# A change to a kernel

A Trainium2 kernel in raw Bass. Each change is traced through the code before it is run; then its result is given, and at the end why.

## The inputs

From the reference program:

~~~python
D_MODEL = 1024
BATCH = 1
SEQ = 1024
DEPTH = 1
N_MEM = 256
DN_HEADS = 4
DN_HEAD_DIM = 128
DN_CONV = 4
DN_CHUNK = 64
SA_HEADS = 4
SA_HEAD_DIM = 64
SA_KV_RANK = 128
IDX_HEADS = 8
IDX_DIM = 64
IDX_TOPK_MAX = 256
QBLOCK = 128
MEM_HEADS = 4
MEM_HEAD_DIM = 64
DN_WIDTH = DN_HEADS * DN_HEAD_DIM
SA_WIDTH = SA_HEADS * SA_HEAD_DIM
MEM_WIDTH = MEM_HEADS * MEM_HEAD_DIM
MIX_WIDTH = DN_WIDTH + SA_WIDTH + MEM_WIDTH
IN_SPLITS = (
    DN_WIDTH, DN_WIDTH, DN_WIDTH, DN_WIDTH, DN_HEADS, DN_HEADS,
    SA_WIDTH, SA_KV_RANK, SA_WIDTH, IDX_HEADS * IDX_DIM, IDX_DIM, IDX_HEADS,
    MEM_WIDTH, MEM_WIDTH,
)
IN_WIDTH = sum(IN_SPLITS)
DEEPNORM_ALPHA = (2.0 * DEPTH) ** 0.25
DEEPNORM_BETA = (8.0 * DEPTH) ** -0.25
LN_EPS = 1e-5
RMS_EPS = 1e-6
kernel_name = 'hybrid_deltanet_dsa_memory_deepnorm'
_drawn_inputs = setup_inputs
def setup_inputs(seed: int = 0) -> dict:
    key = jax.random.key(seed)
    ks = jax.random.split(key, 14)
    nrm = jax.random.normal
    x = nrm(ks[0], (BATCH, SEQ, D_MODEL), jnp.float32)
    mem = nrm(ks[1], (BATCH, N_MEM, D_MODEL), jnp.float32)
    w_in = nrm(ks[2], (DEPTH, D_MODEL, IN_WIDTH), jnp.float32) * D_MODEL ** -0.5
    v0 = 2 * DN_WIDTH
    w_in = w_in.at[:, :, v0:v0 + DN_WIDTH].multiply(DEEPNORM_BETA)
    conv_w = nrm(ks[3], (DEPTH, DN_CONV, 3 * DN_WIDTH), jnp.float32) * DN_CONV ** -0.5
    dn_a_log = jnp.log(jax.random.uniform(ks[4], (DEPTH, DN_HEADS), jnp.float32, 1.0, 16.0))
    dt = jnp.exp(jax.random.uniform(ks[5], (DEPTH, DN_HEADS), jnp.float32,
                                    float(np.log(1e-3)), float(np.log(1e-1))))
    dn_dt_bias = dt + jnp.log(-jnp.expm1(-dt))
    dn_norm_w = 1.0 + 0.02 * nrm(ks[6], (DEPTH, DN_HEAD_DIM), jnp.float32)
    kv_norm_w = 1.0 + 0.02 * nrm(ks[7], (DEPTH, SA_KV_RANK), jnp.float32)
    w_uk = nrm(ks[8], (DEPTH, SA_HEADS, SA_KV_RANK, SA_HEAD_DIM), jnp.float32) * SA_KV_RANK ** -0.5
    w_uv = nrm(ks[9], (DEPTH, SA_HEADS, SA_KV_RANK, SA_HEAD_DIM), jnp.float32) * (SA_KV_RANK ** -0.5 * DEEPNORM_BETA)
    w_mem_kv = nrm(ks[10], (DEPTH, D_MODEL, 2 * MEM_WIDTH), jnp.float32) * D_MODEL ** -0.5
    w_mem_kv = w_mem_kv.at[:, :, MEM_WIDTH:].multiply(DEEPNORM_BETA)
    w_out = nrm(ks[11], (DEPTH, MIX_WIDTH, D_MODEL), jnp.float32) * (MIX_WIDTH ** -0.5 * DEEPNORM_BETA)
    ln_g = 1.0 + 0.02 * nrm(ks[12], (DEPTH, D_MODEL), jnp.float32)
    ln_b = 0.02 * nrm(ks[13], (DEPTH, D_MODEL), jnp.float32)
    return {'x': x, 'mem': mem, 'w_in': w_in, 'conv_w': conv_w, 'dn_a_log': dn_a_log,
            'dn_dt_bias': dn_dt_bias, 'dn_norm_w': dn_norm_w, 'kv_norm_w': kv_norm_w,
            'w_uk': w_uk, 'w_uv': w_uv, 'w_mem_kv': w_mem_kv, 'w_out': w_out,
            'ln_g': ln_g, 'ln_b': ln_b}
def setup_inputs(seed=0):
    import zlib
    import numpy as np
    out = dict(_drawn_inputs(seed))
    spreads = {}
    factors = {'mem': 6.608,
     'dn_a_log': 2.915,
     'dn_norm_w': 59.472,
     'kv_norm_w': 26.665,
     'w_uk': 2.796,
     'w_mem_kv': 5.886,
     'ln_g': 8.359,
     'ln_b': 7.939}
    for name, (base, spread) in spreads.items():
        noise = np.random.default_rng([zlib.crc32(name.encode()), seed]).standard_normal(out[name].shape)
        drawn = base * np.exp(spread * noise) if base else spread * noise
        out[name] = __import__('jax').numpy.asarray(drawn.astype(out[name].dtype))
    for name, factor in factors.items():
        out[name] = (out[name] * factor).astype(out[name].dtype)
    return out
~~~

## The kernel

This version passes the check below. Parts that the changes do not touch are left out, as marked.

~~~python
from contextlib import ExitStack
import numpy as np
import concourse.bass as bass
from concourse import mybir
P = 128
SEQ, DM = 1024, 1024
NB = SEQ // P
KT = DM // P
NMEM = 256
DNH, DND = 4, 128
SAH, SAD, RANK = 4, 64, 128
IXH, IXD = 8, 64
# ... lines 13 to 21 left out
SLOPES = [2.0 ** (-8.0 * (i + 1) / SAH) for i in range(SAH)]
# ... lines 23 to 27 left out
NLEV = 7
# ... lines 29 to 34 left out
N_SIDE = 12
STAGED_MEM = ("kmT", "vm")
N_SLOTS = 3
BLOCK_ORDER = (3, 4, 2, 5, 1, 6, 0, 7)
SELECT_ORDER = (3, 4, 2, 5, 6, 7)
PLACE = {b: n for n, b in enumerate(BLOCK_ORDER)}
XS_W = SAH * (SEQ + P)
MIXT_AT = 10240
# ... lines 43 to 50 left out
C_ID, C_TRI, C_NEG, C_CAUS, C_ONE, C_LEV, C_KT = 0, 128, 256, 384, 512, 640, 640 + (NLEV - LEV0) * 128
C_BIT = C_KT + SEQ
C_ALL = C_BIT + 32
def shape_constants():
# ... lines 55 to 61 left out
    for i in range(LEV0, NLEV):
        s = 1 << i
        at = C_LEV + (i - LEV0) * P
        c[:, at:at + P] = (p // (2 * s) == f // (2 * s)) & (p % (2 * s) < s) & (f % (2 * s) >= s)
# ... lines 66 to 68 left out
def idx_chunks(b):
    w = (b + 1) * P
    return [(0, w)] if w <= 512 else [(0, w // 2), (w // 2, w)]
def score_at(b):
    return sum((i + 1) * P for i in range(2, b))
# ... lines 74 to 79 stand in the diff
    add = plan.append
    selection = [[("count", it, b) for b in group] for it in range(FLOAT_BITS) for group in COUNT_GROUPS]
    selection += [[("reach", 7), ("reach", 2)], [("reach", 6), ("reach", 3)], [("reach", 5), ("reach", 4), ("threshold",)]]
# ... lines 83 to 87 left out
    def select(n=1):
        done = 0
        while selection and done < n and not due:
# ... lines 91 to 124 left out
    def part_of(h, part, second=(), fourth=()):
        units = [[("proj", h, part, t, s)] for t in range(2) for s in range(4)]
        units[1] = [*second, *units[1]]
        units[3] = [*fourth, *units[3]]
# ... lines 129 to 137 left out
    side = [[("side", g, t, s)] for g in range(N_SIDE) for t in range(2) for s in range(4)]
# ... lines 139 to 146 left out
    for unit in first_work:
# ... lines 148 to 150 left out
    first_block = BLOCK_ORDER[0]
    def woven(steps, todo):
        whole, at, n_units = sum(s for s in steps if not isinstance(s, tuple)), 0, len(todo)
# ... lines 154 to 168 left out
    def scores(b, h):
        return [("sc", b, h, c) for c in range(len(idx_chunks(b)))]
    def pair(kind, h, *rest):
        return [(kind, h, a, *rest) for a in range(2)]
    def keys_in(h):
        return [*pair("tok", h, 1), ("ksum", h)]
    def keys_scaled(h):
        return [*pair("GB", h), ("KB", h, 0)], [("KB", h, 1)]
    def product(h):
        return [*pair("U", h), ("diag_out", h)]
    ahead = [*keys_in(0), 1, ("knorm", 0), 1, *sum(keys_scaled(0), []), 1, 1, *pair("KBT", 0), 1, 1, *product(0), *[1] * 6, ("base", 0), *[1] * 6, ("diag_back", 0), 2]
    woven(ahead, [[("silu", 0, 0)], *value_part(0, side[:N_SIDE_AHEAD])])
    side = side[N_SIDE_AHEAD:]
    for h in range(DNH):
        more = h + 1 < DNH
        after = h + 1
        steps = [*pair("At", h), *pair("tok", h, 0), ("diag_load", h), 1, 1, *pair("tok", h, 2), 1, 1]
        for s in range(LEV0, NLEV):
            steps += [*pair("M", h, s), 1.5, 1.5]
            if not more and s < NLEV - 1:
                steps += [("cT", s - LEV0)]
            if s == NLEV - 1 and more:
# ... lines 191 to 202 stand in the diff
            if more or b < N_LAST_FILLED:
                if not more:
                    steps += [[("q_first",)], [("kh", 0, 0)], [("kh", 0, 1)], [("kh", 1, 0)], [("kh", 1, 1), ("qsplit", first_block), ("qsplit", BLOCK_ORDER[1])]][b]
                steps += [("scanV", h, b), 1.2, ("scanS", h, b), 1]
            else:
                n = b - N_LAST_FILLED
                steps += [("scanV", h, b), *scores(first_block, n), ("scanS", h, b), *(scores(first_block, 3) if b == NB - 1 else [])]
        if more:
            work, side = head(after, side[:16]), side[16:]
# ... lines 212 to 230 stand in the diff
    update()
# ... lines 232 to 265 stand in the diff
    assert all(plan.index(("silu", h, 1)) < plan.index(("tok", h, 0, 1)) for h in range(DNH))
    return with_splits(plan)
def group_of(e):
# ... lines 269 to 271 left out
    if k == "proj":
        return f"{'qkv'[e[2]]}{e[1]}"
    if k == "side":
        return f"side{e[1]}"
    return {"kiT": "ki", "kmT": "mk", "vm": "mv", "ckvT": "ckv"}.get(k)
def group_order(plan):
# ... lines 278 to 293 stand in the diff
           "KBT": "L", "U": "L", "At": "D", "M": "D", "XY": "D", "nw": "D", "sc": "L",
           "msc": "A", "mixT": "A", "pT": "A", "mpT": "A", "lat": "O", "o": "O"}
def tiles_of(e):
    k = e[0]
    if k == "proj":
        return [("P", ("proj", *e[1:4]))] if e[4] == 0 else []
    if k == "side":
        return [("P", e[:3])] if e[3] == 0 else []
    if k == "lat":
        return [("O", ("lat", e[1]))] if e[2] == 0 else []
# ... lines 304 to 312 left out
def group_columns():
    side = [OFF["qs"], OFF["qs"] + P, OFF["qm"], OFF["qm"] + P, *[OFF["za"] + i * P for i in range(4)],
# ... lines 315 to 318 left out
        for part in "qkv":
            table[f"{part}{i}"] = [(OFF[part + "a"] + P * i, P)]
    for i, at in enumerate(side):
# ... lines 322 to 324 left out
ROW_OF = {name: i for i, name in enumerate(group_columns())}
def build(nc, x, x_t, mem_t, w_groups, conv_t, dn_a_log, dn_dt_bias, dn_norm_w, kv_norm_w, wuk_r, w_uv, wmem_t, wout_t,
          ln_g, ln_b, consts, side_q, side_z, side_mem, side_o, diag_u, diag_x, diag_y, out, plan=None):
    plan = plan or make_plan()
    ctx = ExitStack()
    with ctx:
# ... lines 331 to 358 left out
        mix_hi = over("mix_hi", 2 * KT * (DM + P) + 8 * P + SEQ + 4 * NMEM, DM, F32R)
# ... lines 360 to 374 left out
        mix_lo = nc.alloc_sbuf_tensor_at("mix_lo", [P, DM], F32R, offset=nc.sbuf_base + 4 * MIXT_AT)
        arena = sb("arena", 24 * 512)
# ... lines 377 to 385 left out
        misc = sb("misc", 64)
# ... lines 387 to 436 left out
        def av(at, n):
            return arena[:, at:at + n]
        def xs_of(b):
            at = 0 if PLACE[b] % 2 else XS_W - SAH * (b + 1) * P
# ... lines 441 to 452 left out
        mp = av(7168, 1024)
        mpT = [av(8192 + i * 512, 512) for i in range(2)]
        mix = av(9216, 1024)
        mixT = [av(MIXT_AT + i * 512, 512) for i in range(2)]
        yres = av(11264, 1024)
        lng, lnb = qkvT[:, 0:1024], qkvT[:, 1024:2048]
        xres = qkvT[:, 2048:3072]
# ... lines 460 to 463 left out
        css, crs = misc[:, 0:8], misc[:, 8:16]
        n_low, n_half, t_sign, n_off, bit_kept, bits, bits_tried, candidate, t_high, t_low = (
            sel[:, i * N_SEL:(i + 1) * N_SEL] for i in range(10))
# ... lines 467 to 473 stand in the diff
        pools = {"P": (0, 1), "L": (2, 3), "D": (4, 5, 6, 7), "A": (4, 5, 6), "O": (0,), "Y": (1, 7)}
        banks = [ctx.enter_context(nc.psum_tensor(f"bank{i}", [P, 512], F32)) for i in range(8)]
        filled_sem = [sem(f"filled{i}") for i in range(8)]
        released_sem = [sem(f"released{i}") for i in range(8)]
        bank_of, use_of, count, uses = {}, {}, {k: 0 for k in pools}, [0] * 8
        for e in plan:
# ... lines 480 to 487 left out
        def vacated(key):
            return released_sem[bank_of[key]], use_of[key] - 1
        def first(key):
            return use_of[key] == 1
        def filled(key):
            return filled_sem[bank_of[key]], use_of[key]
        def released(key):
            return released_sem[bank_of[key]], use_of[key]
# ... lines 496 to 509 left out
        mem_max_ready = sem("mem_max_ready")
# ... lines 511 to 518 left out
        keys_scaled = sem("keys_scaled")
# ... lines 520 to 532 left out
        exps_ready = sem("exps_ready")
# ... lines 534 to 540 left out
        weights_hi_ready = sem("weights_hi_ready")
        weights_split = sem("weights_split")
        mix_hi_ready = sem("mix_hi_ready")
        mix_split = sem("mix_split")
# ... lines 545 to 547 left out
        order = {}
        seen = {}
# ... lines 550 to 552 left out
        groups = group_order(plan)
# ... lines 554 to 586 left out
        xr_sem = sem("xres_loaded")
        ln_sem = sem("lnrows_loaded")
        st_sem = sem("stored")
# ... lines 590 to 595 left out
        def raw(name):
            at, n = 2048 * (place_of[name] % N_SLOTS), 256 if name in ("mk", "mv") else P
            return ring[:, at:at + KT * n].rearrange("p (k n) -> p k n", k=KT)
        def w_lo(name):
            at = 2048 * (place_of[name] % N_SLOTS)
            return ring_r[:, at:at + 1024].rearrange("p (k n) -> p k n", k=KT)
        def w_hi(name):
            at = 2048 * (place_of[name] % N_SLOTS) + 1024
# ... lines 604 to 609 left out
        def _(sp):
            xv = x.rearrange("a (b p) c -> (a b) p c", p=P)
            ov = out.rearrange("a (b p) c -> (a b) p c", p=P)
# ... lines 613 to 652 left out
            for e in plan:
# ... lines 654 to 695 left out
                if e == ("q_first",):
                    sp.wait_ge(*filled(("XY", DNH - 1, 0, NLEV - 1)))
                    sp.wait_ge(side_stored, 16 * (1 + max(n for e_, n in staged_at.items() if e_[0] == "side" and e_[1] < 4)))
# ... lines 699 to 705 left out
            def load_outputs(n):
                sp.dma_start(mix[:, 0:DNW], side_o[BLOCK_ORDER[n]]).then_inc(o_back, 16)
            sp.wait_ge(*filled(last_use[groups[-1]]))
# ... lines 709 to 711 left out
            for i in range(2):
                half = slice(i * 512, (i + 1) * 512)
# ... lines 714 to 719 left out
            load_outputs(0)
            for part in range(3):
                sp.wait_ge(*filled(("tok", DNH - 1, 1, part)))
# ... lines 723 to 744 stand in the diff
        @block.tensor
        def _(pe):
            def group(dst, pairs):
# ... lines 748 to 760 left out
            for e in plan:
                k = e[0]
                if k in ("kiT", "qiT", "ckvT"):
                    t = e[-1]
                    if t == 0:
                        pe.wait_ge(weights_split, order["split", group_of(e)])
                    if not first(e):
                        pe.wait_ge(*vacated(e))
                    for c in range(KT):
                        if k == "kiT" or k == "qiT" and t == 1:
                            pe.wait_ge(x_split, order["x", t, c])
                        last = project(ps(e)[:, :], group_of(e), t, (c,))
                    last.then_inc(fill_of(e), 1)
                elif k == "smallT":
# ... lines 775 to 777 left out
                    if not first(e):
                        pe.wait_ge(*vacated(e))
# ... lines 780 to 822 left out
                    pe.wait_ge(loaded_sem[place_of["mk"] % N_SLOTS], load_need["mk"])
# ... lines 824 to 831 left out
                    pe.wait_ge(loaded_sem[place_of["mv"] % N_SLOTS], load_need["mv"])
# ... lines 833 to 852 left out
                elif k == "proj":
                    h, part, t, s = e[1:]
# ... lines 855 to 863 left out
                elif k == "tok":
                    h, a, part = e[1:]
# ... lines 866 to 1010 left out
                elif k == "mpT":
                    b, i = e[1:]
                    pe.wait_ge(*released(("msc", b, 0)))
                    pe.wait_ge(*released(("msc", b, 1)))
                    if not first(e):
                        pe.wait_ge(*vacated(e))
# ... lines 1017 to 1019 left out
                elif k == "o":
                    b = e[1]
                    pe.wait_ge(*released(("lat", b)))
                    if not first(e):
                        pe.wait_ge(*vacated(e))
                    for h in range(SAH):
                        nc.tensor.matmul(ps(e)[:, h * 64:(h + 1) * 64], latT[:, h * P:(h + 1) * P], wuv[:, h * 64:(h + 1) * 64], start=True, stop=True)
                    pe.wait_ge(*released(("mpT", b, 0)))
                    pe.wait_ge(*released(("mpT", b, 1)))
# ... lines 1029 to 1032 left out
                elif k == "mixT":
                    b, i = e[1:]
                    if i == 0:
                        pe.wait_ge(deltanet_scaled, PLACE[b] + 1)
                    else:
                        pe.wait_ge(*released(("o", b)))
                    if not first(e):
                        pe.wait_ge(*vacated(e))
                    for c in range(4):
                        last = tp(ps(e)[:, c * P:(c + 1) * P], mix[:, (4 * i + c) * P:(4 * i + c + 1) * P])
                    last.then_inc(fill_of(e), 1)
                elif k == "y":
                    b, i, s = e[1:]
# ... lines 1046 to 1056 stand in the diff
                        nc.tensor.matmul(ps(key)[:, :], mh, wout_hi[:, c, half], start=(c == 0), stop=False)
                        nc.tensor.matmul(ps(key)[:, :], mh, wout_lo[:, c, half], start=False, stop=False)
                        last = nc.tensor.matmul(ps(key)[:, :], ml, wout_hi[:, c, half], start=False, stop=(c == KT - 1))
                    if s == 3:
                        last.then_inc(fill_of(key), 1)
        @block.vector
        def _(dve):
            v = nc.vector
            dve_chain = ctx.enter_context(nc.semaphore("dve_chain"))
            steps = [0]
            def link(ins):
                steps[0] += 1
                ins.then_inc(dve_chain, 1)
                dve.wait_ge(dve_chain, steps[0])
# ... lines 1071 to 1080 left out
            def conv_tap(h, part, t, j):
                y = part_all(h, part)[:, t, :]
                at = 3 - j
# ... lines 1084 to 1110 left out
            for e in plan:
                k = e[0]
                if k == "x":
# ... lines 1114 to 1122 stand in the diff
                    v.tensor_copy(sm[:, :, P:P + 16], ps(e)[:, 0:NB * 16].rearrange("p (b c) -> p b c", b=NB)).then_inc(release_of(e), 1)
                elif k == "cTok":
                    dve.wait_ge(*filled(e))
# ... lines 1126 to 1129 left out
                elif k == "kiT":
                    cols = slice(e[1] * 512, (e[1] + 1) * 512)
                    dve.wait_ge(key_hi_ready, order[e])
                    v.tensor_tensor(klo[0:IXD, cols], ps(e)[0:IXD, :], khi[0:IXD, cols].bitcast(F32), ALU.subtract)
                    v.tensor_tensor(klo[IXD:P, cols], ps(e)[0:IXD, :], khi[0:IXD, cols].bitcast(F32), ALU.subtract)
                    v.tensor_copy(ki_raw[IXD:N_KI, cols], ps(e)[IXD:N_KI, :]).then_inc(release_of(e), 1)
                elif k == "qiT":
                    m, t = e[1:]
                    dve.wait_ge(query_hi_ready, order[e])
# ... lines 1139 to 1147 left out
                elif k == "idx":
# ... lines 1149 to 1151 left out
                    at = score_at(b)
# ... lines 1153 to 1165 left out
                elif k == "update":
# ... lines 1167 to 1175 left out
                    else:
# ... lines 1177 to 1184 left out
                        if bit == 0:
                            low, carry, up = bit_kept.bitcast(U32), n_off.bitcast(U32), bits_tried.bitcast(U32)
# ... lines 1187 to 1199 left out
                elif k == "reach":
# ... lines 1201 to 1203 left out
                    link(v.tensor_scalar(picked_above[:, 0:w], score[:, score_at(b):score_at(b + 1)], t_high[:, one], 0.0, ALU.is_ge, ALU.add,
                                         accum_out=n_low[:, one]))
# ... lines 1206 to 1247 left out
                elif k == "conv":
                    h, part, t = e[1:]
# ... lines 1250 to 1287 left out
                elif k == "tok" and e[3] == 2:
                    h, a, part = e[1:]
# ... lines 1290 to 1362 left out
                elif k == "sc":
# ... lines 1364 to 1371 left out
                    if c == len(idx_chunks(b)) - 1:
# ... lines 1373 to 1375 left out
                        v.tensor_scalar(nmx[:, h:h + 1], mxp[:, 2 * h:2 * h + 1], -SLOPES[h], None, ALU.mult).then_inc(head_max_ready, 1)
                elif k == "msc":
                    b, i = e[1:]
                    dve.wait_ge(*filled(e))
                    link(v.tensor_reduce(mmx[:, 2 * i:2 * i + 2], ps(e)[:, :].rearrange("p (h n) -> p h n", h=2), AX, ALU.max))
                    v.tensor_scalar(mmx[:, 2 * i:2 * i + 2], mmx[:, 2 * i:2 * i + 2], -0.125, None, ALU.mult).then_inc(mem_max_ready, 1)
                elif k == "pT" and e[2] % 2:
                    dve.wait_ge(*filled(e))
                    v.tensor_copy(pTb[(order[e] - 1) % 3], ps(e)[:, :]).then_inc(release_of(e), 1)
                elif k == "mpT" and e[2] == 1:
                    dve.wait_ge(*filled(e))
                    v.tensor_copy(mpT[1], ps(e)[:, :]).then_inc(release_of(e), 1)
                elif k == "rinv":
                    b = e[1]
                    dve.wait_ge(exps_ready, SAH * (PLACE[b] + 1))
                    dve.wait_ge(*released(("msc", b, 0)))
# ... lines 1392 to 1407 stand in the diff
                    dve.wait_ge(gates_back[PLACE[b] % 2], 16 * (PLACE[b] // 2 + 1))
                    gate = zgT[:, PLACE[b] % 2, 4 * i:4 * i + 4, :]
                    if i == 0:
                        v.scalar_tensor_tensor(quad(mixT[0]), quad(ps(e)[:, :]), nrmw, gate, ALU.mult, ALU.mult).then_inc(release_of(e), 1)
                    else:
                        v.tensor_tensor(quad(mixT[1]), quad(ps(e)[:, :]), gate, ALU.mult).then_inc(release_of(e), 1)
                elif k == "y" and e[3] == 3:
                    b, i = e[1:3]
                    e = e[:3]
                    if i == 0:
                        dve.wait_ge(xr_sem, 16 * (PLACE[b] + 1))
                        if PLACE[b]:
                            dve.wait_ge(st_sem, 16 * PLACE[b])
                    dve.wait_ge(*filled(e))
                    yh = yres[:, i * 512:(i + 1) * 512]
                    v.scalar_tensor_tensor(yh, xres[:, i * 512:(i + 1) * 512], ALPHA, ps(e)[:, :], ALU.mult, ALU.add).then_inc(release_of(e), 1)
                    dve.wait_ge(*released(e))
                    link(v.bn_stats(bst[:, 6 * i:6 * i + 6], yh))
                    if i == 1:
                        v.bn_aggr(mv, bst).then_inc(ln_stats_ready, 1)
                elif k == "ln":
                    b = e[1]
                    dve.wait_ge(ln_rstd_refined, PLACE[b] + 1)
                    v.tensor_scalar(yres, yres, mv[:, 0:1], rstd, ALU.subtract, ALU.mult).then_inc(ln_scaled, 1)
                    if b == BLOCK_ORDER[-1]:
# ... lines 1433 to 1435 left out
                        v.tensor_tensor(yres, yres, lnb, ALU.add).then_inc(row_finished, 1)
        @block.scalar
        def _(act):
            sc = nc.scalar
            act_chain = ctx.enter_context(nc.semaphore("act_chain"))
            steps = [0]
            def link(ins):
                steps[0] += 1
                ins.then_inc(act_chain, 1)
                act.wait_ge(act_chain, steps[0])
            def copy(dst, src, scale=1.0):
                return sc.activation(dst, src, ACT.Copy, scale=scale)
            def square_output(h, b):
# ... lines 1449 to 1451 left out
                sc.activation(junk[:, :], o_head[:, b, :], ACT.Square,
                              accum_out=s_oss[:, b * 4 + h:b * 4 + h + 1]).then_inc(output_squares_ready, 1)
            silu_loaded = [False]
            def exp_ln_table():
                if silu_loaded[0]:
                    sc.preload_act_table_set("natural_log_exp_and_others")
                    silu_loaded[0] = False
            sc.preload_act_table_set("natural_log_exp_and_others")
            act.wait_ge(small_constants_set, 1)
            for e in plan:
# ... lines 1462 to 1468 stand in the diff
                    act.wait_ge(x_sem[t * KT // 2 + c // 2], 16)
                    copy(x_hi[:, t, c, :], x_raw[:, t, c, :]).then_inc(x_hi_ready, 1)
                elif k == "split":
                    name = e[1]
                    if name[:3] == "out":
                        act.wait_ge(w_sem[int(name[3:]) // 4], 16)
                        copy(out_piece(wout_hi, name), out_piece(wout, name)).then_inc(weights_hi_ready, 1)
                    else:
                        act.wait_ge(loaded_sem[place_of[name] % N_SLOTS], load_need[name])
                        copy(w_hi(name), raw(name)).then_inc(weights_hi_ready, 1)
                elif k == "kiT":
                    act.wait_ge(*filled(e))
                    for odd in range(2):
                        last = copy(khi[IXD * odd:IXD * odd + IXD, e[1] * 512:(e[1] + 1) * 512], ps(e)[0:IXD, :])
                    last.then_inc(key_hi_ready, 1)
                elif k == "ckvT":
                    act.wait_ge(*filled(e))
                    copy(ckv_raw[:, e[1] * 512:(e[1] + 1) * 512], ps(e)[:, :]).then_inc(release_of(e), 1)
# ... lines 1487 to 1492 left out
                elif k == "side" and e[1] >= 4 and e[3] == 3:
# ... lines 1494 to 1496 left out
                    sc.activation(stage[:, :], ps(key)[:, :], ACT.Silu).then_inc(release_of(key), 1)
                elif k in STAGED_MEM:
# ... lines 1499 to 1501 left out
                    copy(stage[:, :], ps(e)[:, :]).then_inc(release_of(e), 1)
# ... lines 1503 to 1509 left out
                elif k == "count":
# ... lines 1511 to 1518 left out
                    sc.activation(signs[order[e] % 2][:, 0:w], score[:, score_at(b):score_at(b + 1)], ACT.Sign, scale=-1.0,
                                  bias=candidate[:, b - 2:b - 1], accum_out=n_low[:, b - 2:b - 1]).then_inc(keys_counted, 1)
# ... lines 1521 to 1548 left out
                elif k == "proj" and e[4] == 3:
                    h, part, t = e[1:4]
# ... lines 1551 to 1556 left out
                elif k == "silu":
                    h, part = e[1:]
# ... lines 1559 to 1584 left out
                elif k == "KBT":
                    h, a = e[1:]
                    act.wait_ge(*filled(e))
                    copy(row(a, R_KBT), ps(e)[:, :]).then_inc(release_of(e), 1)
                elif k == "M":
                    h, a, s = e[1:]
                    act.wait_ge(*filled(e))
                    copy(row(a, R_M1), ps(e)[:, :]).then_inc(release_of(e), 1)
                elif k == "nw":
                    h, a = e[1:]
                    act.wait_ge(*filled(e))
                    copy(row(a, R_NW), ps(e)[:, :], -1.0).then_inc(release_of(e), 1)
                elif k == "scanS":
                    h, b = e[1:]
                    if b:
# ... lines 1600 to 1602 left out
                        copy(o_head[:, b, :], ps(("O", h, b))[:, 0:P], s_eG[:, h * NB + b:h * NB + b + 1]).then_inc(state_outputs_ready, 1)
                    if h or b:
                        square_output(*((h, b - 1) if b else (h - 1, NB - 1)))
                elif k == "finals":
                    square_output(DNH - 1, NB - 1)
                    act.wait_ge(q_squares_summed, 2 * DNH)
                    link(sc.activation(s_f.rearrange("p (b h) -> p b h", h=DNH), s_ssq.rearrange("p (h b) -> p b h", h=DNH), ACT.Ln, bias=eps_rms))
                    sc.activation(s_f, s_f, ACT.Exp, scale=-0.5).then_inc(query_norms_ready, 1)
                    act.wait_ge(output_squares_scaled, 1)
                    link(sc.activation(s_orn, s_y, ACT.Ln))
                    sc.activation(s_orn, s_orn, ACT.Exp, scale=-0.5).then_inc(output_norms_ready, 1)
                elif k == "sc":
                    b, h, c = e[1:]
# ... lines 1616 to 1629 stand in the diff
                    copy(pTb[(order[e] - 1) % 3], ps(e)[:, :]).then_inc(release_of(e), 1)
                elif k == "lat" and e[2] == e[1]:
                    key = ("lat", e[1])
                    act.wait_ge(*filled(key))
                    copy(latT, ps(key)[:, :]).then_inc(release_of(key), 1)
# ... lines 1635 to 1645 stand in the diff
                    link(sc.activation(rstd, mv[:, 1:2], ACT.Ln, bias=eps_ln))
                    sc.activation(rstd, rstd, ACT.Exp, scale=-0.5).then_inc(ln_rstd_ready, 1)
        @block.gpsimd
        def _(pool):
            g = nc.gpsimd
            pool_chain = ctx.enter_context(nc.semaphore("pool_chain"))
            steps = [0]
            def link(ins):
                steps[0] += 1
                ins.then_inc(pool_chain, 1)
                pool.wait_ge(pool_chain, steps[0])
# ... lines 1657 to 1672 left out
            for e in plan:
# ... lines 1674 to 1697 left out
                elif k == "base":
# ... lines 1699 to 1705 left out
                    for i in range(BASE - 1):
                        m, n = BASE - 1 - i, i + 1
                        part = step_tmp[:, 0:m * n].rearrange("p (r c) -> p r c", c=n)
# ... lines 1709 to 1722 left out
                elif k == "rstd":
                    b = e[1]
                    pool.wait_ge(ln_rstd_ready, PLACE[b] + 1)
                    link(g.tensor_scalar(s_y[:, 0:1], mv[:, 1:2], LN_EPS, None, ALU.add))
                    refine(rstd, s_y[:, 0:1], s_tmp[:, 0:1]).then_inc(ln_rstd_refined, 1)
                elif k == "qsplit":
                    n = PLACE[e[1]]
                    pool.wait_ge(*queries_loaded(n))
                    if n == 0:
                        pool.wait_ge(*filled(("M", DNH - 1, 1, NLEV - 1)))
                    elif n == 1:
                        pool.wait_ge(side_stored, 16 * len(staged))
                    else:
                        before = BLOCK_ORDER[n - 2]
# ... lines 1737 to 1745 stand in the diff
                    b = e[1]
                    pool.wait_ge(o_back, 16 * (PLACE[b] + 1))
                    m = mix[:, 0:512].rearrange("p (h d) -> p h d", h=4)
                    g.tensor_tensor(m, m, s_orn[:, 4 * b:4 * b + 4].unsqueeze(2).broadcast_to([P, 4, P]), ALU.mult).then_inc(deltanet_scaled, 1)
                elif k == "ln" and e[1] != BLOCK_ORDER[-1]:
                    b = e[1]
                    pool.wait_ge(ln_scaled, PLACE[b] + 1)
                    if PLACE[b] == 0:
                        pool.wait_ge(ln_sem, 32)
                    link(g.tensor_tensor(yres, yres, lng, ALU.mult))
                    g.tensor_tensor(yres, yres, lnb, ALU.add).then_inc(row_finished, 1)
def kernel(**inputs):
# ... lines 1758 to 1764 left out
    groups = _np.zeros((len(ROW_OF), P, KT, P), w_in.dtype)
    for name, pieces in group_columns().items():
        at = 0
# ... lines 1768 to 1784 left out
    for name, a in laid.items():
        a = _np.ascontiguousarray(a)
        arrays[f"in_{name}"] = a
        args.append(nc.dram_tensor(f"in_{name}", a.shape, _mybir.dt.from_np(a.dtype), kind="ExternalInput").ap())
    for name, shape in (("side_q", (4, P, SEQ)), ("side_z", (KT, P, SEQ)), ("side_mem", (2, P, 2 * NMEM)), ("side_o", (NB, P, DNW)),
                        *((f"diag_{n}", (LANES * DIAG_ROW,)) for n in "uxy")):
        args.append(nc.dram_tensor(name, shape, _mybir.dt.float32, kind="Internal").ap())
    args.append(nc.dram_tensor("out_y", (1, SEQ, DM), _mybir.dt.float32, kind="ExternalOutput").ap())
# ... lines 1793 to 1795 left out
~~~

## The check

Each version is built for the chip and then run in the instruction-level simulator with its race detector on. The run must end, and the outputs must be finite and agree with the reference within bounds. A version can fail by a data race, a semaphore race, a deadlock, NaN or inf, wrong values, a read of memory that it has not written, or a refusal by the build. The simulator fills memory that was never written with NaN and refuses most reads of bytes that still belong to an earlier tile.

## Change 1, to the kernel above

~~~diff
--- before.py
+++ after.py
@@ -74,6 +74,7 @@
 SCORE_W = score_at(NB)
 N_SIDE_AHEAD = 16
 N_LAST_FILLED = 5
+LOW_BEHIND = 4
 SELECT_RATE = 0.82
 def make_plan():
     plan = []
@@ -191,12 +192,14 @@
                 steps += [("knorm", after)]
             steps += pair("XY", h, s)
             if s == NLEV - 1 and more:
-                steps += [*keys_scaled(after)[0], 1.5, *keys_scaled(after)[1], 1.5]
+                steps += [*keys_scaled(after)[0], 1.5, *keys_scaled(after)[1], *pair("nw", h), 1.5]
+            elif s == NLEV - 1:
+                steps += [1.5, *pair("nw", h), 1.5]
             else:
                 steps += [1.5, 1.5]
             if s == NLEV - 2 and more:
                 steps += keys_in(after)
-        steps += [*pair("nw", h), 1]
+        steps += [1]
         for b in range(NB):
             if more:
                 steps += {1: pair("KBT", after), 2: product(after), 4: [("base", after)], 6: [("diag_back", after)]}.get(b, [])
@@ -212,19 +215,20 @@
         else:
             work, side = side, []
         woven(steps, work)
-    add(("finals",))
     def attention(b):
-        units = [[("pT", b, k)] for k in range(b + 1)] + [[("mpT", b, i)] for i in range(2)]
-        units[0].append(("rinv", b))
+        units = [[("mpT", b, 0)], [("mpT", b, 1)], *[[("pT", b, k)] for k in range(b + 1)]]
+        units[min(3, b + 2)].append(("rinv", b))
+        units += [[] for _ in range(max(0, 5 - len(units)))]
         for k in range(b + 1):
-            units[k + 2].append(("lat", b, k))
+            if k + 4 < len(units):
+                units[k + 4].append(("lat", b, k))
+            else:
+                units.append([("lat", b, k)])
         return units
-    def output(b):
-        return [[("mixT", b, 0), ("mixT", b, 1)], [("mix_split", b)], [], *[[("y", b, 0, s)] for s in range(4)]]
-    def second_half(b):
-        return [("y", b, 1, s) for s in range(4)]
-    def normalise(b):
-        return [("rstd", b), ("ln", b)]
+    def half_out(b, i):
+        s0 = 2 * i
+        pieces = [[("y", b, c, s0 + s)] for c in range(2) for s in range(2)]
+        return [[("mixT", b, i)], [("mix_split", b, i)], [], *pieces]
     def merged(*queues):
         placed = sorted(((i + off) / (len(q) + off), qi, i) for qi, (off, q) in enumerate(queues) for i in range(len(q)))
         return [queues[qi][1][i] for _, qi, i in placed]
@@ -232,34 +236,53 @@
     while selection:
         select()
         update()
-    for e in [("msc", first_block, 0), ("msc", first_block, 1), ("deltanet_scale", first_block)]:
-        add(e)
+    last = BLOCK_ORDER[-1]
     for n, b in enumerate(BLOCK_ORDER):
-        queues = [(0, attention(b))]
+        prev, nb = BLOCK_ORDER[n - 1] if n else None, BLOCK_ORDER[n + 1] if n + 1 < NB else None
+        queues, held = [(0, attention(b))], []
+        if n == 0:
+            queues[0][1][2:2] = [[("msc", b, 0)], [("msc", b, 1)]]
+            queues[0][1][0:2] = []
+            queues[0][1][6:6] = [[("mpT", b, 0)], [("mpT", b, 1)]]
+            queues[0][1][2].append(("finals",))
+        if nb is not None:
+            at = [scores(nb, h) for h in range(SAH)]
+            at[1] = [*at[1], *([("qsplit", BLOCK_ORDER[n + 2])] if n + 2 < NB else [])]
+            at[3:3] = [[("msc", nb, 0)], [("msc", nb, 1)]]
+            queues.append((0.5, at))
+        if n == 1:
+            before = half_out(prev, 0)
+            after = half_out(prev, 1)
+            out = [*before[:2], *after[:2], *[[("y", prev, c, s)] for c in range(2) for s in range(4)]]
+        elif n:
+            out = half_out(prev, 1)
+        else:
+            out = [[("split", f"out{i}")] for i in range(4)]
         if n:
-            before = output(BLOCK_ORDER[n - 1])
-            before[2].append(("deltanet_scale", b))
-            queues.append((1, before))
-        if n > 1:
-            for e in normalise(BLOCK_ORDER[n - 2]):
-                add(e)
-        if n + 1 < NB:
-            nb = BLOCK_ORDER[n + 1]
-            queues.append((0.5, [scores(nb, h) for h in range(SAH)]))
-        if n < 2:
-            queues.append((2, [[("split", f"out{i}")] for i in range(4 * n, 4 * n + 4)]))
+            out[-1].append(("rstd", prev))
+            mine = half_out(b, 0)
+            mine[0].insert(0, ("deltanet_scale", b))
+            if n == 1:
+                for i in range(4):
+                    out[i].append(("split", f"out{i + 4}"))
+            mine[2].append(("ln", prev))
+            held = mine[-2:]
+            queues.append((1, [*out, *mine[:-2]]))
+        else:
+            queues.append((4, out))
         for unit in merged(*queues):
             for e in unit:
                 add(e)
-        if n + 1 < NB:
-            add(("msc", nb, 0))
-            add(("msc", nb, 1))
-        if n + 2 < NB:
-            add(("qsplit", BLOCK_ORDER[n + 2]))
-        last = second_half(BLOCK_ORDER[n - 1]) if n else []
-        for e in [*last[:3], ("o", b), *last[3:]]:
-            add(e)
-    for e in [*normalise(BLOCK_ORDER[-2]), *sum(output(BLOCK_ORDER[-1]), []), *second_half(BLOCK_ORDER[-1]), *normalise(BLOCK_ORDER[-1])]:
+        for unit in held[:1]:
+            for e in unit:
+                add(e)
+        add(("o", b))
+        if n == 0:
+            add(("deltanet_scale", b))
+        for unit in held[1:]:
+            for e in unit:
+                add(e)
+    for e in [*sum(half_out(last, 1), []), ("rstd", last), ("ln", last)]:
         add(e)
     assert plan.index(("At", DNH - 1, 1)) < plan.index(("reach", 7))
     assert all(plan.index(("At", h - 1, 1)) < plan.index(("conv", h, 1, 0)) for h in range(1, DNH))
@@ -278,16 +301,29 @@
     return list(dict.fromkeys(g for g in map(group_of, plan) if g))
 def with_splits(plan):
     groups = group_order(plan)
-    steps, seen, done = [], set(), {e[1] for e in plan if e[0] == "split"}
+    steps, seen, used, late = [], set(), 0, []
+    done = {e[1] for e in plan if e[0] == "split"}
     for e in plan:
         g = group_of(e)
-        if g and g not in seen:
-            seen.add(g)
-            for ahead in groups[len(seen):len(seen) + 1]:
-                if ahead not in done and ahead not in ("mk", "mv"):
-                    steps.append(("split", ahead))
-                    done.add(ahead)
+        if g:
+            used += 1
+            if g not in seen:
+                seen.add(g)
+                used = 1
+                for ahead in groups[len(seen):len(seen) + 1]:
+                    if ahead not in done and ahead not in ("mk", "mv"):
+                        steps.append(("split", ahead))
+                        done.add(ahead)
+                        late = [("low", ahead)]
+                        if e[0] not in ("proj", "side"):
+                            steps += late
+                            late = []
+            if used == LOW_BEHIND:
+                steps += late
+                late = []
         steps.append(e)
+        if e[0] == "split":
+            steps.append(("low", e[1]))
     return steps
 POOL_OF = {"kiT": "P", "qiT": "P", "ckvT": "P", "smallT": "P", "cTok": "P", "idx": "D", "gate_sums": "P",
            "kmT": "P", "vm": "P", "cT": "P", "kh": "P", "GB": "D",
@@ -467,7 +503,9 @@
         signs = [cst[:, C_KT + i * 512:C_KT + (i + 1) * 512].bitcast(BF16) for i in range(2)]
         eps_rms, eps_ln, one1 = misc[:, 16:17], misc[:, 17:18], misc[:, 18:19]
         mxp, nmx = misc[:, 20:28], misc[:, 28:32]
-        sums, rinv = misc[:, 32:40], misc[:, 40:48]
+        rinv = misc[:, 40:48]
+        def sums_of(n):
+            return misc[:, 56:64] if n % 2 else misc[:, 32:40]
         mmx = misc[:, 48:52]
         bst, mv, rstd, ealog = hsc[:, 0:12], hsc[:, 12:14], hsc[:, 14:15], misc[:, 52:56]
         ss_k, ln_k, rs_k, f_kb, f_kd = (hsc[:, 16 + 8 * i:24 + 8 * i] for i in range(5))
@@ -723,22 +761,27 @@
             sp.wait_ge(keys_selected, N_SEL)
             sp.dma_start(lng, ln_g.broadcast_to([P, DM])).then_inc(ln_sem, 16)
             sp.dma_start(lnb, ln_b.broadcast_to([P, DM])).then_inc(ln_sem, 16)
+            sp.dma_start(xres, xv[BLOCK_ORDER[0]]).then_inc(xr_sem, 16)
             for n, b in enumerate(BLOCK_ORDER):
                 if n + 2 < NB:
                     sp.wait_ge(*filled(("msc", b, 1)))
                     load_queries(n + 2)
                 if n:
-                    sp.wait_ge(*filled(("mixT", BLOCK_ORDER[n - 1], 0)))
-                    load_outputs(n)
-                if n:
-                    sp.wait_ge(*released(("y", BLOCK_ORDER[n - 1], 0)))
-                    sp.wait_ge(*released(("y", BLOCK_ORDER[n - 1], 1)))
+                    before = BLOCK_ORDER[n - 1]
+                    if n == 1:
+                        sp.wait_ge(*filled(("mixT", before, 0)))
+                        load_outputs(1)
+                    sp.wait_ge(*released(("mixT", before, 1)))
                     if n + 1 < NB:
                         load_gates(n + 1)
-                sp.dma_start(xres, xv[b]).then_inc(xr_sem, 16)
-                if n:
+                    sp.wait_ge(*released(("y", before, 0)))
+                    sp.wait_ge(*released(("y", before, 1)))
+                    sp.dma_start(xres, xv[b]).then_inc(xr_sem, 16)
+                    if n + 1 < NB:
+                        sp.wait_ge(*filled(("mixT", b, 0)))
+                        load_outputs(n + 1)
                     sp.wait_ge(row_finished, n)
-                    sp.dma_start(ov[BLOCK_ORDER[n - 1]], yres).then_inc(st_sem, 16)
+                    sp.dma_start(ov[before], yres).then_inc(st_sem, 16)
             sp.wait_ge(row_finished, NB)
             sp.dma_start(ov[BLOCK_ORDER[-1]], yres).then_inc(st_sem, 16)
             sp.wait_ge(st_sem, 16 * NB)
@@ -1046,11 +1089,10 @@
                     key = e[:3]
                     if PLACE[b] == 0:
                         pe.wait_ge(weights_split, order["split", f"out{4 * i + s}"])
-                    if s == 0:
-                        if i == 0:
-                            pe.wait_ge(mix_split, PLACE[b] + 1)
-                        if not first(key):
-                            pe.wait_ge(*vacated(key))
+                    if i == 0 and s % 2 == 0:
+                        pe.wait_ge(mix_split, order["mix_split", b, s // 2])
+                    if s == 0 and not first(key):
+                        pe.wait_ge(*vacated(key))
                     half = slice(i * 512, (i + 1) * 512)
                     for c in (2 * s, 2 * s + 1):
                         mh, ml = mix_hi[:, c * P:(c + 1) * P], mix_lo[:, c * P:(c + 1) * P]
@@ -1114,9 +1156,9 @@
                     t, c = e[1:]
                     dve.wait_ge(x_hi_ready, order[e])
                     v.tensor_tensor(x_lo[:, t, c, :], x_raw[:, t, c, :], x_hi[:, t, c, :].bitcast(F32), ALU.subtract).then_inc(x_split, 1)
-                elif k == "split" and e[1][:3] != "out":
+                elif k == "low" and e[1][:3] != "out":
                     name = e[1]
-                    dve.wait_ge(weights_hi_ready, order[e])
+                    dve.wait_ge(weights_hi_ready, order["split", e[1]])
                     v.tensor_tensor(w_lo(name), raw(name), w_hi(name).bitcast(F32), ALU.subtract).then_inc(weights_split, 1)
                 elif k == "smallT":
                     dve.wait_ge(*filled(e))
@@ -1392,16 +1434,17 @@
                     dve.wait_ge(*released(("msc", b, 1)))
                     if PLACE[b]:
                         dve.wait_ge(*released(("o", BLOCK_ORDER[PLACE[b] - 1])))
-                    link(v.reciprocal(rinv, sums))
+                    link(v.reciprocal(rinv, sums_of(PLACE[b])))
                 elif k == "o":
                     b = e[1]
                     dve.wait_ge(*filled(e))
                     h8 = "p (h d) -> p h d"
                     v.tensor_tensor(mix[:, 512:1024].rearrange(h8, h=8), ps(e)[:, :].rearrange(h8, h=8), bc(rinv, 64), ALU.mult).then_inc(release_of(e), 1)
                 elif k == "mix_split":
-                    b = e[1]
-                    dve.wait_ge(mix_hi_ready, PLACE[b] + 1)
-                    v.tensor_tensor(mix_lo[:, :], av(MIXT_AT, DM), mix_hi[:, :].bitcast(F32), ALU.subtract).then_inc(mix_split, 1)
+                    b, i = e[1:]
+                    part = slice(i * 512, (i + 1) * 512)
+                    dve.wait_ge(mix_hi_ready, order["mixT", b, i])
+                    v.tensor_tensor(mix_lo[:, part], mixT[i], mix_hi[:, part].bitcast(F32), ALU.subtract).then_inc(mix_split, 1)
                 elif k == "mixT":
                     b, i = e[1:]
                     dve.wait_ge(*filled(e))
@@ -1462,7 +1505,7 @@
                 k = e[0]
                 if k in ("silu", "side"):
                     silu_loaded[0] = silu_loaded[0] or k == "silu" or e[1] >= 4 and e[3] == 3
-                elif k in ("gates", "knorm", "GB", "finals"):
+                elif k in ("gates", "knorm", "GB", "sc", "finals"):
                     exp_ln_table()
                 if k == "x":
                     t, c = e[1:]
@@ -1616,14 +1659,14 @@
                     if c == len(idx_chunks(b)) - 1:
                         act.wait_ge(head_max_ready, SAH * PLACE[b] + h + 1)
                         p_ = xs_of(b)[:, h, :]
-                        sc.activation(p_, p_, ACT.Exp, scale=SLOPES[h], bias=nmx[:, h:h + 1], accum_out=sums[:, h:h + 1]).then_inc(exps_ready, 1)
+                        sc.activation(p_, p_, ACT.Exp, scale=SLOPES[h], bias=nmx[:, h:h + 1], accum_out=sums_of(PLACE[b])[:, h:h + 1]).then_inc(exps_ready, 1)
                 elif k == "msc":
                     b, i = e[1:]
                     act.wait_ge(mem_max_ready, 2 * PLACE[b] + i + 1)
                     for m in range(2):
                         g = 2 * m + i
                         last = sc.activation(mp[:, g * 256:(g + 1) * 256], ps(e)[:, m * 256:(m + 1) * 256], ACT.Exp, scale=0.125,
-                                             bias=mmx[:, 2 * i + m:2 * i + m + 1], accum_out=sums[:, 4 + g:5 + g])
+                                             bias=mmx[:, 2 * i + m:2 * i + m + 1], accum_out=sums_of(PLACE[b])[:, 4 + g:5 + g])
                     last.then_inc(release_of(e), 1)
                 elif k == "pT" and e[2] % 2 == 0:
                     act.wait_ge(*filled(e))
@@ -1635,11 +1678,10 @@
                 elif k == "mpT" and e[2] == 0:
                     act.wait_ge(*filled(e))
                     copy(mpT[0], ps(e)[:, :]).then_inc(release_of(e), 1)
-                elif k == "mixT" and e[2] == 1:
-                    b = e[1]
-                    act.wait_ge(*released(("mixT", b, 0)))
-                    act.wait_ge(*released(("mixT", b, 1)))
-                    copy(mix_hi[:, :], av(MIXT_AT, DM)).then_inc(mix_hi_ready, 1)
+                elif k == "mixT":
+                    b, i = e[1:]
+                    act.wait_ge(*released(e))
+                    copy(mix_hi[:, i * 512:(i + 1) * 512], mixT[i]).then_inc(mix_hi_ready, 1)
                 elif k == "rstd":
                     b = e[1]
                     act.wait_ge(ln_stats_ready, PLACE[b] + 1)
@@ -1737,9 +1779,9 @@
                         pool.wait_ge(*filled(("sc", before, SAH - 1, len(idx_chunks(before)) - 1)))
                     link(g.tensor_copy(q_hi(n), q_raw(n)))
                     g.tensor_tensor(q_lo(n), q_raw(n), q_hi(n).bitcast(F32), ALU.subtract).then_inc(head_queries_split, 1)
-                elif k == "split" and e[1][:3] == "out":
+                elif k == "low" and e[1][:3] == "out":
                     name = e[1]
-                    pool.wait_ge(weights_hi_ready, order[e])
+                    pool.wait_ge(weights_hi_ready, order["split", e[1]])
                     g.tensor_tensor(out_piece(wout_lo, name), out_piece(wout, name), out_piece(wout_hi, name).bitcast(F32),
                                     ALU.subtract).then_inc(weights_split, 1)
                 elif k == "deltanet_scale":
~~~

### Trace

1. The diff, hunk by hunk.
- Constant `LOW_BEHIND = 4`.
- Plan: the `("nw", h)` pair moves into the last level's steps (pool D).
- Plan: `attention` puts `mpT` first, `pT` next and `lat` two `pT` behind. `output` and `second_half` become `half_out(b, i)`; the steps of `normalise` are added inline.
- Plan: the block loop now weaves `msc` of the next block, `qsplit`, `mixT`, `mix_split` and `y` halves into one merge. Block one's `msc` and `finals` join its own attention queue. Pools A, L, O and Y and buffers `mp`, `mpT`, `pTb`, `mix` are concerned.
- `with_splits`: a `("low", name)` step separates the subtraction from `split`.
- `sums` becomes `sums_of(n)`: `misc[:, 32:40]` or `misc[:, 56:64]`.
- SP: `xres`, gates, outputs and store are reordered.
- PE `y`: waits `mix_split` once per half.
- DVE: `low`, `rinv` and per-half `mix_split`.
- ACT: the table switch gains `"sc"`; `sums_of`; `mix_hi` is copied per half.
- Pool: `low` for the out pieces.

2. `nw`: on PE it follows `XY` of the last level in the same loop trip, as before, only with less idle work after it. Its copy is `copy(row(a, R_NW), ps(e)[:, :], -1.0)` behind `filled(e)`. The PE waits of `nw` are left out. Nothing printed breaks.

3. `attention` for b=3. The base list is mpT0, mpT1, pT0, pT1, pT2, pT3; `units[min(3, 5)]` puts `rinv` behind pT1. lat0 goes to unit 4, lat1 to unit 5, and lat2 and lat3 are appended. Is a `pTb` slot reused early? pT3 takes pT0's slot, and PE issues lat0 before pT3. MATMULs start and complete in program order by the Trainium skill (TensorE page), so `filled` of pT3 implies lat0 has read. For b=0, padding gives five units with lat0 in unit 4; b=1 gives six. The slot order closes on PE order.

4. `sums_of`: could the exponentials of place n+2 overwrite the half that `rinv` of place n reads? ACT waits `head_max_ready, SAH * PLACE[b] + h + 1`, or `mem_max_ready`. DVE makes those increments in iteration n+1, after `link(v.reciprocal(rinv, sums_of(PLACE[b])))` of iteration n, whose link waits for completion. Columns 56:64 fit in `misc` (64 wide) and clash with no printed view; lines 460 to 463 are left out. Closed by the link.

5. `mmx`: `rinv(b)` waits for both `released(("msc", b, ...))`, so a later `msc` on DVE must follow it. The next block's msc0 has key 3.5/6.5 = 0.538. `rinv` has 3/10 at n=0, 3/9 for b=4, 3/7 for b=2, 3/6 for b=1 and 2/5 for b=0. It is always earlier, so `mmx` is safe.

6. `mp`: there is one buffer, `mp = av(7168, 1024)`. ACT `msc` writes `mp[:, g * 256:(g + 1) * 256]` with g = 2m+i, and PE `mpT` consumes it. Does the next block's `msc` always come after this block's `mpT`? For n≥1, mpT0 and mpT1 sit at keys 0 and 1/len, with len at least 5, below 0.538. PE then runs both before `msc(nb, 0)`. ACT's write depends on that `msc` through DVE, and PE order covers the reads.

7. The same for n=0, by hand. The attention list starts mpT0, mpT1, pT0, pT1+rinv, pT2+lat0, pT3+lat1, lat2, lat3.
- `[2:2]` inserts msc(3,0) and msc(3,1).
- `[0:2] = []` removes both mpT.
- `[6:6]` puts them back after pT3+lat1.

The result is msc0, msc1, pT0+finals, pT1+rinv, pT2+lat0, pT3+lat1, mpT0, mpT1, lat2, lat3: ten units with offset 0. mpT(3,0) has key 6/10 = 0.6 and mpT(3,1) 0.7. The scores queue is sc0, sc1+qsplit, sc2, msc(4,0), msc(4,1), sc3 with offset 0.5: msc(4,0) is 0.538 and msc(4,1) is 4.5/6.5 = 0.692. The merged order is therefore msc(4,0), mpT(3,0), msc(4,1), mpT(3,1).

8. What holds ACT's write for msc(4,0) behind the transposes of block 3? ACT waits only `mem_max_ready, 2 * PLACE[b] + i + 1` = 3. DVE raises that after `dve.wait_ge(*filled(e))` for msc(4,0) and its two instructions. PE fills msc(4,0) before it issues mpT(3,0). So the chain PE msc(4,0) → DVE → ACT Exp into `mp` columns 0:256 and 512:768 contains no `mpT(3, ...)`. PE's `mpT` waits only for `released(("msc", 3, 0))` and `(3, 1)`, both earlier, and for `vacated(e)`.

9. Can `vacated` order them? If pool A rotates over banks 4, 5, 6 (the allocation lines are left out), the sequence pT2, pT3, msc(4,0), mpT(3,0), msc(4,1), mpT(3,1) makes mpT(3,0) wait for pT2's release, which precedes ACT's msc(4,0) and orders nothing against it. mpT(3,1) would wait for the release of msc(4,0) itself, and so read columns already overwritten with block 4's exponentials. The first pair is a race between PE reads and an ACT write; the second would also be wrong data. A PE wait hidden in the `msc` lines could not order it after a later PE instruction without hanging; the printed ACT and DVE branches have no such wait.

10. Remaining places.
- SP: qsplit for place n+2 needs `load_queries(n + 2)` in SP trip n. For n=2, SP must first pass trip 1's `row_finished, 1`, raised by Pool's `ln` of place 0 inside iteration 1, ahead of that qsplit. No cycle.
- `load_outputs(n + 1)` waits `filled(("mixT", b, 0))`, so `mix[:, 0:512]` has been read; deltanet_scale for the next place is in the next iteration.
- `xres` is reloaded after both `y` are released, so its readers have finished.
- `mix_split`: ACT waits `released(e)` per half; DVE waits `order["mixT", b, i]`; PE waits per half at s = 0 and 2 for i=0. Reuse of a `mix_hi` half happens a block later, behind the old block's `y`. The printed order shows no gap.
- `low`: steps are emitted in split order within each engine. A pending `late` could be lost only if a new group arrives within four uses; the left-out plan lines decide that.

11. Weighing. Nothing earlier in the run shows a printed fault. In the first block's attention, block 4's memory exponentials are written into the single `mp` buffer with nothing ordering them after block 3's transposes. The race detector should meet this before the values are compared. Forecast: a data race on `mp`, with wrong values behind it.

Verdict before the run: it fails with a data race (chance of passing: 7 in 100).

### Result

The version failed with a data race.

~~~text
RaceCondition: Single-core race (core 0)
WRITE(arena) without proper synchronization with prior op READ(arena) which is PE instruction #2367, but this WRITE is only synchronized with PE instructions through #2366.
Prior Instruction I-3476 :  PE Matmult wait:S[released5]>=67 out=[dt.float32@bank5_set:[[512, 128], [1, 128]]] in=[dt.float32@cst_set:[[2080, 128], [1, 128]], dt.float32@arena_set+7168:[[12288, 128], [1, 128]]] start_tensor_calc=True stop_tensor_calc=True is_transpose=True tile_size=(128, 128) tile_position=(0, 0) 
Current Instruction I-8277 : ACT Activation wait:S[mem_max_ready]>=3 out=[dt.float32@arena_set+7168:[[12288, 128], [1, 256]], dt.float32@misc_set+60:[[64, 128], [1, 1]]] in=[dt.float32@bank4_set:[[512, 128], [1, 256]], dt.float32@misc_set+48:[[64, 128], [1, 1]], 0.125, 0] func=ActivationFunctionType.Exp 
~~~

## Trying a fix

Steps 7 and 8 of the trace found this fault. The write at `arena` 7168, waiting for `mem_max_ready` at 3, is ACT's `msc(4,0)`; PE #2367 is the first transpose of `mpT(3,0)`, behind the fill at #2366. Placing both `mpT` units at index 4 gives keys 0.4 and 0.5, before 0.538; later blocks need nothing.

~~~diff
--- before.py
+++ after.py
@@ -244,5 +244,5 @@
             queues[0][1][2:2] = [[("msc", b, 0)], [("msc", b, 1)]]
             queues[0][1][0:2] = []
-            queues[0][1][6:6] = [[("mpT", b, 0)], [("mpT", b, 1)]]
+            queues[0][1][4:4] = [[("mpT", b, 0)], [("mpT", b, 1)]]
             queues[0][1][2].append(("finals",))
         if nb is not None:
~~~

PE now issues both transposes of block 3 before it fills `msc(4,0)`, so the chain through DVE orders ACT's write after their reads. `finals` and `rinv` keep their units, and each `lat` still precedes the reuse of its `pTb` slot. The bank rotation changes, and `mpT` is written earlier in the arena. The larger risk is a later fault that the race hid, above all in query loads behind left-out lines. Passing is likely. Chance of passing: 80 in 100.

The patched version failed with a data race.

~~~text
RaceCondition: Single-core race (core 0)
WRITE(q_odd_blocks_58) without proper synchronization with prior op READ(q_odd_blocks_lo_59) which is PE instruction #2381, but this WRITE is only synchronized with PE instructions through #2371. The current op is SDMA packets on HWDGE queue of SP (qSPDynamicHW) engines 0,1,2,3,4,5,6,7,8,9,10,11,12,13,14,15 (#140 on engine 0).
Prior Instruction I-3497 :  PE Matmult out=[dt.float32@bank3_set:[[512, 128], [1, 320]]] in=[dt.float32r@key_stack_last_68_set+320:[[1024, 128], [1, 320]], dt.float32r@q_odd_blocks_lo_59_set+384:[[512, 128], [1, 128]]] start_tensor_calc=False stop_tensor_calc=True tile_size=(128, 128) tile_position=(0, 0)  update:S[filled3]++1
[cut]
~~~

### A second try, on top of the first

The first race is gone: PE has passed both transposes, and the message, cut after its first instruction, names another race that it hid. SP's DMA writes `q_odd_blocks_58`. PE #2381 reads `q_odd_blocks_lo_59` from 384, in bank 3 of pool L, with 320 columns from key column 320: head 3, second chunk, of block 4, so `sc(4,3,1)`. In SP's trip n=1, `load_queries(3)` waits only for `filled(("msc", b, 1))`, likely #2371. The line `at[3:3]` put both `msc` before head 3's scores, so that wait no longer covers them; the message shows that the load overlaps the low parts. SP has to wait for the last score chunk too. Pool's `qsplit` already has such a wait. Moving `msc` back would undo the weave and shift its key against `mpT`.

~~~diff
--- before.py
+++ after.py
@@ -766,4 +766,5 @@
                 if n + 2 < NB:
                     sp.wait_ge(*filled(("msc", b, 1)))
+                    sp.wait_ge(*filled(("sc", b, SAH - 1, len(idx_chunks(b)) - 1)))
                     load_queries(n + 2)
                 if n:
~~~

The new wait covers the last score matmul of the block whose query slot is reloaded; PE completes in order, so all earlier heads are covered, and the `msc` wait stays. In trip n those scores belong to the iteration before `qsplit` of place n+2, so no cycle arises. The key is the one Pool already uses for its own wait. What remains is a further hidden fault in later blocks or left-out lines, so passing is likely but not certain. Chance of passing: 82 in 100.

The patched version passed the check.

The run confirms that no race or wrong value is left in the check; the patched version was not run on a chip. Both edits cure: the first puts PE's reads of `mp` before ACT's write, and the second puts `load_queries` behind the score reads. They give up the later place of `mpT` in the first trip and the load's overlap with the last head's scores; the weave stays. The second edit was not run alone.

## Why change 1 failed

Among PE instructions, a completed one vouches only for itself and earlier ones. That follows from PE's program order, which the Trainium skill's TensorE page gives for matmuls, and the first message agrees. Before the change, `add(("msc", nb, 0))` stood after the merged loop, behind this block's `mpT` and every `sc` of the next block, so PE order protected both the `mp` buffer and the query slot.

The second fault falls under the same rule: where one PE fill is all that orders a load after PE's reads of the slot's old contents, each of those reads must stand no later than that fill in PE's order.

A chip is exposed too: the Trainium skill's architecture page calls unsynchronised access to the same memory a real hazard; no run on a chip shows whether it strikes.

The trace in hindsight. The forecast was right, by the true cause: steps 7 and 8 decided it, and their keys recount correctly. Step 2 is false in "only with less idle work after it": the filler after `nw` grows from 1 to 2.5 (1.5 plus 1).

Step 9 rested on left-out allocation lines; the message's bank4 and bank5 fit its rotation. Its claim that mpT(3,1) would "read columns already overwritten" rests on left-out read columns, and no run shows it. The patched version issues that transpose before msc(4,0), so it lacks this hazard.

Step 10 checked the `load_queries(n + 2)` trip only for a cycle and so missed the second fault. With change 1, msc(b, 1) precedes the last `sc` of b for every place after the first, so `filled(("msc", b, 1))` no longer vouches for that `sc`. The run after the first try shows the race for block 4. That the load overlaps the low query parts could be read from that message alone, since the buffer lines are left out. The body of `load_queries` and PE's `sc` branch are left out too, and the message is cut before its second instruction, so the second try inferred the trip and #2371 from the printed waits; the passing run agrees with that.

To carry over. When a plan change moves the next block's producer into the same weave as this block's consumer of a single buffer, compute both merge keys for the specially built first trip too. A wait derived from an earlier PE instruction does not cover a later PE read, so recheck every wait, a DMA's included, on an instruction that the change places ahead of a read which it used to follow.
